# A change to a kernel

A Trainium2 kernel in raw Bass. Each change is traced through the code before it is run; then its result is given, and at the end why.

## The inputs

From the reference program:

~~~python
D_MODEL = 1024
BATCH = 1
SEQ = 256
DEPTH = 1
HEAD_DIM = 64
SCALE = HEAD_DIM ** -0.5
NEG_INF = -1e30
EPS = 1e-6
A_GROUPS = ((128, 1), (512, 4), (2048, 16))
A_HEADS_PER_GROUP = 4
A_HEADS = A_HEADS_PER_GROUP * len(A_GROUPS)
A_WIDTH = A_HEADS * HEAD_DIM
A_OUT = A_HEADS_PER_GROUP * HEAD_DIM
A_BLOCK = max(w // d for w, d in A_GROUPS)
LRU_WIDTH = D_MODEL // 2
LRU_BLOCKS = 8
LRU_BLOCK_DIM = LRU_WIDTH // LRU_BLOCKS
CONV_WIDTH = 4
LRU_C = 8.0
C_HEADS = 8
C_WIDTH = C_HEADS * HEAD_DIM
MOBA_BLOCK = 256
MOBA_TOPK = 3
MOBA_Q_CHUNK = 32
REL_BUCKETS = 32
REL_MAX_DIST = 2048
REL_HEADS = A_HEADS + C_HEADS
FFN_HIDDEN = -(-8 * D_MODEL // (3 * 256)) * 256
IN_SIZES = (A_WIDTH, A_WIDTH, A_WIDTH, LRU_WIDTH, LRU_WIDTH, C_WIDTH, C_WIDTH, C_WIDTH, 3 * D_MODEL)
IN_COLS = sum(IN_SIZES)
DEPTH_2 = 2
ROPE_THETA = 10000.0
Q_BLOCK = 128
A_HEADS_2 = 8
A_KV_HEADS = 2
A_WINDOW = 128
B_HEADS = 4
IDX_HEADS = 4
IDX_DIM = 64
IDX_TOPK_MAX = 256
C_HEADS_2 = 4
C_NOPE = 64
def setup_inputs(seed=0):
    out = dict(first_inputs(seed))
    for name, value in second_inputs(seed + 1).items():
        if name != "x":
            out[name + "_2"] = value
    return out
def setup_inputs(seed=0):
    import zlib
    import numpy as np
    out = dict(_drawn_inputs(seed))
    spreads = {}
    factors = {'lru_ba': 8.0,
     'lru_bx': 6.514,
     'attn_sinks_2': 5.63,
     'c_q_norm_g_2': 4.216,
     'c_kv_norm_g_2': 8.0}
    for name, (base, spread) in spreads.items():
        noise = np.random.default_rng([zlib.crc32(name.encode()), seed]).standard_normal(out[name].shape)
        drawn = base * np.exp(spread * noise) if base else spread * noise
        out[name] = jnp.asarray(drawn.astype(out[name].dtype))
    for name, factor in factors.items():
        out[name] = (out[name] * factor).astype(out[name].dtype)
    return out
~~~

## The kernel

This version passes the check below. Parts that the changes do not touch are left out, as marked.

~~~python
import math
from contextlib import ExitStack
import numpy as np
import concourse.bass as bass
from concourse import mybir
F32 = mybir.dt.float32
F32R = mybir.dt.float32r
ALU = mybir.AluOpType
ACT = mybir.ActivationFunctionType
AX = mybir.AxisListType
P = 128
S = 256
TT = S // P
D = 1024
# ... lines 15 to 30 left out
N_EXP, D_EXP = 16, 256
# ... lines 32 to 39 left out
TW = 2048
# ... lines 41 to 80 left out
        order.extend((kind, e, part) for part in range(parts_of(kind, e)))
# ... lines 82 to 102 left out
PAIR_ORDER = [key for key in RAW_ORDER if key[0] in "PQ"]
MOE_AT = {key: n for n, key in enumerate(MOE_ORDER)}
FIRST_LOOP = MOE_AT["B", 0, 1] + 1
RAW = 6
def moe_tile(l, kind, e, part=0):
# ... lines 108 to 112 left out
def raw_sequence():
    at, pair_at = {}, {}
    seq = []
    def add(slot, transfers, table, n):
        table[n] = len(seq)
        seq.append((slot, transfers, table is pair_at, n))
# ... lines 119 to 124 left out
        for i, (kind, e, part) in enumerate(RAW_ORDER):
            if kind in "PQ":
                add(i % RAW, 4 if kind == "P" else 2, pair_at, pair_tile(l, kind, e, part))
# ... lines 128 to 132 left out
def landed_at(i):
    return 16 * sum(transfers for slot, transfers, pair, n in RAW_SEQ[:i + 1] if slot == RAW_SEQ[i][0])
# ... lines 135 to 148 left out
OUT_BANK = (0, 6)
WARM = {0: 2, 1: 3, 9: 1, 10: 1, 11: 1, 12: 2}
def rel_bucket(dist):
    max_exact = REL_BUCKETS // 2
    d = np.maximum(dist, 0)
    df = np.maximum(d, 1).astype(np.float32)
    large = max_exact + (np.log(df / np.float32(max_exact)) / np.float32(math.log(REL_MAX / max_exact))
# ... lines 156 to 162 stand in the diff
    c = np.zeros((P, C_ALL), np.float32)
    c[:, C_ID:C_ID + P] = np.eye(P)
    delta = np.arange(P)[:, None] + P - np.arange(S)[None, :]
    c[:, C_MC:C_MC + S] = np.where(delta >= 0, 0, NEG)
    c[:, C_MA:C_MA + S] = np.where((delta >= 0) & (delta < 128), 0, NEG)
    pos = np.arange(S).astype(np.float32)
    for dim, cc, ss in ((64, C_CC, C_SS), (32, C_CC16, C_SS16)):
        inv = (1.0 / (10000.0 ** (np.arange(0, dim, 2, dtype=np.float32) / np.float32(dim)))).astype(np.float32)
        ang = pos[:, None] * inv[None, :]
# ... lines 172 to 184 stand in the diff
    for g, d in enumerate(DILATIONS):
        oh[REL_BUCKETS + g] = np.where((dist >= 0) & (dist % d == 0) & (dist <= N_BACK * d), 0, NEG)
    oh[REL_BUCKETS + 3] = np.where(dist >= 0, 0, NEG)
    ind = np.zeros((4, A_HEADS + C_HEADS), np.float32)
    for h in range(A_HEADS):
        ind[h // A_PER, h] = 1
    ind[3, A_HEADS:] = 1
    return {"shape_consts": c, "shape_buckets": oh, "shape_groups": ind}
def spread(ap, at, n):
    dims = [list(x) for x in ap.ap]
    dims.insert(at, [0, n])
    return bass.AP(ap.tensor, ap.offset, dims)
# ... lines 197 to 214 left out
def build(nc, I, out):
    with ExitStack() as ctx:
# ... lines 217 to 220 left out
        ps = ctx.enter_context(nc.psum_tensor("ps", [P, 8, 512], F32))
        def banks(a, b):
            return ps[:, a:b, :].rearrange("p a b -> p (a b)")
        raw = sb("raw", [P, 3, TW])
        whi = sb("whi", [P, 3, TW], F32R)
        wlo = sb("wlo", [P, 3, TW], F32R)
# ... lines 227 to 232 left out
        x_tok = sb("x_tok", [P, TT, D])
        cst = sb("cst", [P, C_ALL])
# ... lines 235 to 242 left out
        def carve(at, *shape):
            n = int(np.prod(shape))
            assert at + n <= arena_w
            v = arena[:, at:at + n]
            if len(shape) == 2:
                return v.rearrange("p (a b) -> p a b", a=shape[0])
            if len(shape) == 3:
                return v.rearrange("p (a b c) -> p a b c", a=shape[0], b=shape[1])
            return v
# ... lines 252 to 280 left out
        o0 = N_EXP * S
# ... lines 282 to 306 left out
        xg_hi = moe_r[:, 0:KD * SLOTS].rearrange("p (k s) -> p k s", k=KD)
        xg_lo = moe_r[:, KD * SLOTS:2 * KD * SLOTS].rearrange("p (k s) -> p k s", k=KD)
        m0 = o1 + 5376
        put = moe_r[:, m0:m0 + TT * SLOTS].rearrange("p (t s) -> p t s", t=TT)
        put_t = moe_r[:, m0 + 1280:m0 + 2048].rearrange("p (s t) -> p s t", s=3)
        hidden_pairs = carve(m0 + 768, 2, 2, P)
        xg_pairs = carve(m0 + 2048, KD, 64)
        g4_both = moe_r[:, m0 + 2560:m0 + 2576].rearrange("p (t k) -> p t k", t=TT)
# ... lines 315 to 335 stand in the diff
        inside = carve(m1 + 436, TT)
        raw_more = [carve(m1 + 440, TW), carve(2 * KD * SLOTS, TW), carve(2 * KD * SLOTS + TW, TW)]
        def raw_of(c, v=0):
            if isinstance(v, int) and raw_slot(c + 3 * v) >= 3:
                return raw_more[raw_slot(c + 3 * v) - 3]
            return raw[:, raw_slot(c + 3 * v) if isinstance(v, int) else c % 3, :]
        def raw_pair(n):
            return raw_more[pair_slot(n) - 3] if pair_slot(n) >= 3 else raw[:, pair_slot(n), :]
        xt_hi, xt_lo = (x[:, 0:8, :].rearrange("p a b -> p (a b)").rearrange("p (t d) -> p t d", t=TT) for x in (mix_hi, mix_lo))
        def by_rows(x, t):
            return x[:, t, :].rearrange("p (h j d) -> p h j d", h=2, j=4)
        def by_fours(x, t):
            return x[:, t, :].rearrange("p (h d j) -> p h j d", h=2, j=4)
# ... lines 349 to 358 left out
        def tiny(n):
# ... lines 360 to 363 left out
        st = tiny(24).rearrange("p (a b) -> p a b", a=2)
        mv = tiny(4).rearrange("p (a b) -> p a b", a=2)
        var = tiny(2)
        rstd = tiny(2)
        mhalf = tiny(4)
        negm = tiny(16).rearrange("p (a b) -> p a b", a=4)
        den = tiny(16).rearrange("p (a b) -> p a b", a=4)
        esink = tiny(16).rearrange("p (a b) -> p a b", a=4)
        rden = tiny(16).rearrange("p (a b) -> p a b", a=4)
        sinks = tiny(8)
        nsink = tiny(8)
        best = tiny(8)
        wi = tiny(8).rearrange("p (a b) -> p a b", a=2)
        cst4 = tiny(24).rearrange("p (a b) -> p a b", a=4)
        cvar = tiny(4)
        crstd = tiny(4)
        rbias = tiny(16)
        rt = [tiny(32).rearrange("p (a b) -> p a b", a=2) for _ in range(3)]
        rs = tiny(4)
# ... lines 383 to 385 left out
        bd_a = cst[:, 128:640].rearrange("p (c e) -> p c e", c=LC)
        bd_x = cst[:, 640:1152].rearrange("p (c e) -> p c e", c=LC)
# ... lines 388 to 401 left out
        tr_full, tr_hi, tr_lo = sem("tr_full"), sem("tr_hi"), sem("tr_lo")
# ... lines 403 to 433 left out
        rt_full, rt_exp, sc_turned, one_ready, counted, ord_ready, put_ready = (
            sem("rt_full"), sem("rt_exp"), sem("sc_turned"), sem("one_ready"), sem("counted"), sem("ord_ready"), sem("put_ready"))
        xt_h, xt_l, xg_full, xg_h, xg_l = sem("xt_h"), sem("xt_l"), sem("xg_full"), sem("xg_h"), sem("xg_l")
# ... lines 437 to 522 left out
        def _(sp):
            def room(i):
                pair, n = raw_user(i)
                if pair:
                    sp.wait_ge(pair_used, n + 1)
                elif n >= 0:
                    sp.wait_ge(hi_made, n + 1)
                    sp.wait_ge(lo_made, n + 1)
            def load(c, v, n, src):
                if not isinstance(v, int):
                    apart(sp, hi_made, v * 3 + (c - 2))
                    sp.wait_ge(lo_made, v * 3 + (c - 2))
# ... lines 535 to 539 left out
                sp.dma_start(d, src).then_inc(raw_in[raw_slot(c + 3 * v) if isinstance(v, int) else c % 3], 16)
            w_in = I["w_in"][0].rearrange("(k p) c -> p k c", p=P)
            for t in range(TT):
                sp.dma_start(x_tok[:, t, :], I["x"][0, t * P:(t + 1) * P, :]).then_inc(x_in[t], 16)
            for n, tile in enumerate(COL_TILES):
                load(n, 0, TW, w_in[:, :, tile * 256:(tile + 1) * 256])
            load(T_PA, 0, TW, I["p_a"][0].rearrange("(k p) c -> p k c", p=P))
            for j in range(2):
                load(T_PB + j, 0, TW, I["p_b"][0].rearrange("(k p) c -> p k c", p=P)[:, :, j * 512:(j + 1) * 512])
            for j in range(2):
                load(T_PC + j, 0, TW, I["p_c"][0].rearrange("(k p) c -> p k c", p=P)[:, :, j * 512:(j + 1) * 512])
            for j in range(4):
                load(T_WO + j, 0, TW, I["w_out"][0].rearrange("(a k p) c -> a p k c", k=2, p=P)[j])
            w_gu = I["w_gu"][0].rearrange("(k p) c -> p k c", p=P)
            w_dn = I["w_down"][0].rearrange("(a k p) c -> a p k c", k=2, p=P)
            load(T_FFN, 0, TW, w_gu[:, :, 0:256])
            load(T_FFN + 1, 0, TW, w_gu[:, :, FFN:FFN + 256])
            with sp.Fori(1, FFN_E) as e:
                load(T_FFN - 1, e, TW, w_gu[:, :, bass.ds(e * 256, 256)])
                load(T_FFN, e, TW, w_gu[:, :, bass.ds(e * 256 + FFN, 256)])
                load(T_FFN + 1, e, TW, w_dn[e - 1])
            load(T_FFN + 3 * FFN_E - 1, 0, TW, w_dn[FFN_E - 1])
# ... lines 562 to 567 left out
            def load_gate_up(n, row, k0, kk):
                room(RAW_AT[n])
                for i, w in enumerate(w_gate_up):
                    d = raw_of(n)[:, i * kk * 256:(i + 1) * kk * 256].rearrange("p (k c) -> p k c", k=kk)
                    sp.dma_start(d, w[row][:, k0 // 4, k0 % 4:k0 % 4 + kk, :]).then_inc(raw_in[raw_slot(n)], 16)
            for l in range(LAYERS):
# ... lines 574 to 578 left out
                for i, (j, c0, bank) in enumerate(L_SINGLES):
                    load(t0 + j, 0, TW, w_in2[l, :, :, c0:c0 + 256])
                    if i == 0:
                        load(t0 + J_UKV, 0, 512, I["w_ukv_2"][l])
                for j in range(4):
                    load(t0 + J_WO + j, 0, TW, w_o2[l * 4 + j])
                load(t0 + J_RT, 0, 128, w_rt)
                sp.wait_ge(o_ready, l * U_PER + (U_L0 + U_PER))
                if l == 0:
                    sp.dma_start(g_fin, rows_of(I["g_final"])).then_inc(g_in, 16)
                sp.dma_start(ln_g, rows_of(I["ln1_g_2"][l])).then_inc(gln_in, 16)
                sp.dma_start(ln_b, rows_of(I["ln1_b_2"][l])).then_inc(gln_in, 16)
                sp.wait_ge(tok_ready, l * 8 + 4)
                sp.dma_start(ln_g, rows_of(I["ln2_g_2"][l])).then_inc(gln_in, 16)
                sp.dma_start(ln_b, rows_of(I["ln2_b_2"][l])).then_inc(gln_in, 16)
                sp.wait_ge(ord_ready, l + 1)
                first = {}
# ... lines 596 to 602 stand in the diff
                    kk = 4 // parts_of(kind, e)
                    for part in range(parts_of(kind, e)):
                        load_gate_up(moe_tile(l, kind, e, part), row(e), 4 * half + kk * part, kk)
                def down(e):
                    c = D // parts_of("D", e)
                    for part in range(parts_of("D", e)):
                        load(moe_tile(l, "D", e, part), 0, 2 * c, w_d[row(e)][:, :, part * c:(part + 1) * c])
                def pair_in(x, i):
                    n = pair_tile(l, "P", x, i)
                    room(PAIR_AT[n])
                    for b in range(2):
                        for j, w in enumerate(w_gate_up):
                            d = raw_pair(n)[:, (2 * b + j) * 512:(2 * b + j + 1) * 512].rearrange("p (k c) -> p k c", k=2)
                            sp.dma_start(d, w[row(12 + 2 * x + b)][:, i // 2, i % 2 * 2:i % 2 * 2 + 2, :]).then_inc(raw_in[pair_slot(n)], 16)
                def pair_out(x, half):
                    n = pair_tile(l, "Q", x, half)
                    room(PAIR_AT[n])
                    for b in range(2):
                        d = raw_pair(n)[:, b * 1024:(b + 1) * 1024].rearrange("p (c d) -> p c d", c=2)
                        sp.dma_start(d, w_d[row(12 + 2 * x + b)][:, :, half * 512:half * 512 + 512]).then_inc(raw_in[pair_slot(n)], 16)
# ... lines 623 to 638 left out
            sp.wait_ge(tok_ready, 8 * LAYERS - 2)
            sp.dma_start(rows[:, 0, :], x_tok[:, 0, :]).then_inc(out_done, 16)
            for half in range(2):
                cols = slice(half * 512, half * 512 + 512)
                sp.wait_ge(tok_ready, 8 * LAYERS - 1 + half)
                sp.dma_start(rows[:, 1, cols], x_tok[:, 1, cols]).then_inc(out_done, 16)
            sp.wait_ge(out_done, 48)
        @block.gpsimd
        def _(pool):
# ... lines 648 to 684 left out
            pool.dma_start(cst[:, P:C_ALL], I["shape_consts"][:, P:C_ALL]).then_inc(c2_in, 16)
# ... lines 686 to 752 left out
        def _(pe):
# ... lines 754 to 822 left out
            def keep_warm(bank, n, rows=idle_rows):
                for _ in range(n):
                    pe.matmul(ps[:, bank, :].rearrange("p (a b) -> p a b", a=2), rows[:, 0, 0:P], rows, start=True, stop=True)
# ... lines 826 to 992 left out
            def experts(c0, v0, count):
                def gate_up(c, v, e):
                    first = isinstance(e, int) and e == 0
# ... lines 996 to 1014 left out
            for l in range(LAYERS):
# ... lines 1016 to 1052 left out
                else:
                    keep_warm(2, 4)
                    turn(x_tok, 0, l * 8 - 4, first_bank=2)
                    for half in range(2):
                        tile_ready(T_L + half, v)
                        for t in range(TT):
# ... lines 1059 to 1061 left out
                            x = half_columns(0, half, t, None, lambda: pe.wait_ge(tr_hi, l * 12 + 2 * t + half - 3),
                                             lambda: pe.wait_ge(tr_lo, l * 12 + 2 * t + half - 3))
# ... lines 1064 to 1160 left out
                def out_part(j, t, halves=(0, 1)):
# ... lines 1162 to 1166 left out
                    for half in halves:
                        d = slice(half * 512, half * 512 + 512)
# ... lines 1169 to 1175 left out
                def route(t, half, products):
                    n = T_L + J_RT
                    wh = whi[:, n % 3, 0:128].rearrange("p (k c) -> p k c", k=KD)
                    wl = wlo[:, n % 3, 0:128].rearrange("p (k c) -> p k c", k=KD)
                    m = slice(t * P, (t + 1) * P)
                    for k in range(4 * half, 4 * half + 4):
                        for i in products:
                            a, b = ((wh, act_hi), (wl, act_hi), (wh, act_lo))[i]
                            x = pe.matmul(ps[0:16, 4, m], a[:, k, :], b[:, k, m], start=k == 0 and i == 0, stop=k == KD - 1 and i == 2)
                    return x
                nu = l * U_PER + U_L0
                for i in range(U_PER + 3):
# ... lines 1188 to 1198 left out
                    if i in WARM:
                        keep_warm(2 if i == 1 else 3, WARM[i])
                    if 2 <= i < U_PER + 2:
                        turn_probs(unit_layer(i - 2), nu + (i - 2))
                    if i == U_PER + 2:
                        pe.wait_ge(tr_lo, l * 12 + 2)
# ... lines 1205 to 1212 left out
                turn_mix(1)
                out_part(0, 1)
                out_part(1, 1)
                pe.wait_ge(tr_lo, l * 12 + 4)
                for t in range(TT):
                    out_part(2, t)
                    out_part(3, t)
# ... lines 1220 to 1231 stand in the diff
                    pe.wait_ge(tr_lo, l * 12 + 7 + half)
                    x = route(1, half, (2,))
                x.then_inc(tile_used, 1)
                pe.wait_ge(rt_exp, l + 1)
# ... lines 1236 to 1256 stand in the diff
                    x.then_inc(xg_full, 1)
                def gather_gates():
                    pe.wait_ge(xg_l, l * KD + KD)
                    pe.wait_ge(g4_l, l + 1)
                    for q in range(3):
                        o = ps[:, KD - 1, SLOTS + q * 8:SLOTS + q * 8 + 8]
                        for t in range(TT):
                            x = pe.matmul(o, put[:, t, q * P:(q + 1) * P], g4_both[:, t, :], start=t == 0, stop=t == TT - 1)
                    x.then_inc(gsl_full, 1)
                def half_hidden(kind, p):
# ... lines 1267 to 1270 left out
                    for part in range(parts):
                        n = moe_tile(l, kind, e, part)
                        tile_ready(n)
                        wh = whi[:, n % 3, 0:TW // parts].rearrange("p (two k c) -> p two k c", two=2, k=kk)
                        wl = wlo[:, n % 3, 0:TW // parts].rearrange("p (two k c) -> p two k c", two=2, k=kk)
                        k0 = (0 if kind == "A" else 4) + part * kk
                        for i, q in enumerate((0, 1) if wide(e) else (e // 4 - 1,)):
# ... lines 1278 to 1283 left out
                            m = slice(q * P, (q + 1) * P)
# ... lines 1285 to 1303 left out
                    n = pair_tile(l, "P", x, i)
# ... lines 1305 to 1341 left out
                def down(p):
                    e = MOE_SEQ[p]
                    parts = parts_of("D", e)
                    first, last = run_begins(p), run_ends(p)
# ... lines 1346 to 1420 left out
        def _(act):
            link = Chain(act, act_seq)
            def split_hi(c, v=0, n=TW):
# ... lines 1424 to 1429 left out
                act.activation(whi[:, c % 3, 0:n], raw_of(c, v)[:, 0:n], ACT.Copy).then_inc(hi_made, 1)
            def turned_hi(n, dst, first_bank):
                for t in range(TT):
                    for half in range(2):
                        act.wait_ge(tr_full, n * 4 + (2 * t + half + 1))
                        act.activation(dst[:, 4 * half:4 * half + 4, t * P:(t + 1) * P],
                                       ps[:, first_bank + 2 * t + half, :].rearrange("p (k c) -> p k c", k=4), ACT.Copy).then_inc(tr_hi, 1)
# ... lines 1437 to 1450 left out
            def probs_out(u, n):
# ... lines 1452 to 1455 left out
                act.activation(pt[:, 0:m], banks(2, 4)[:, 0:m], ACT.Copy).then_inc(pt_ready, 1)
# ... lines 1457 to 1482 left out
            def evac(s):
# ... lines 1484 to 1514 left out
                act.activation(dst, src, ACT.Copy).then_inc(ring_free, 1)
            for s in range(N_COL):
# ... lines 1517 to 1522 left out
                if s == 4:
# ... lines 1524 to 1526 left out
                    act.activation(ext, ps[0:20, 7, :], ACT.Copy).then_inc(ext_sb, 1)
# ... lines 1528 to 1568 left out
            act.activation(mix_hi[:, 2:6, :], xc, ACT.Copy).then_inc(hb_hi, 1)
# ... lines 1570 to 1573 left out
            for j in range(2):
                act.wait_ge(m_ready, j + 1)
                act.activation(act_hi[:, 4 * j:4 * j + 4, :], merged[:, 4 * j:4 * j + 4, :], ACT.Copy).then_inc(m_hi, 1)
# ... lines 1577 to 1583 left out
            def experts(c0, v0, count):
# ... lines 1585 to 1589 left out
                def hidden(e, c, v, dst=hid_hi):
# ... lines 1591 to 1593 left out
                    act.activation(dst, f_t.rearrange("p (a b) -> p a b", a=2), ACT.Copy).then_inc(hid_h, 1)
# ... lines 1595 to 1615 left out
            for l in range(LAYERS):
# ... lines 1617 to 1629 left out
                def evac_pair(q, t):
# ... lines 1631 to 1639 left out
                    act.activation(dst, src, ACT.Copy).then_inc(ring_free, 1)
                def evac_single(i):
                    j, c0, bank = L_SINGLES[i]
                    act.wait_ge(tile_used, l * L_TILES + (T_L + j + 1))
                    act.activation(h[:, :, c0:c0 + 256], ps[:, bank, :].rearrange("p (a b) -> p a b", a=2), ACT.Copy).then_inc(ring_free, 1)
# ... lines 1645 to 1674 left out
                act.activation(mix_hi[:, 0:3, :], banks(2, 4)[:, 0:768].rearrange("p (a b) -> p a b", b=S), ACT.Copy)\
# ... lines 1676 to 1679 left out
                for t in range(TT):
                    act.activation(q_c[:, t, :], ps[:, 4 + t, 0:384], ACT.Copy).then_inc(ukv_sb, 1)
# ... lines 1682 to 1685 left out
                for t in range(TT):
                    act.activation(kv_c[:, t, :], ps[:, 6 + t, :], ACT.Copy).then_inc(ukv_sb, 1)
# ... lines 1688 to 1693 left out
                def mix_turned(half):
                    for t in range(TT):
                        act.wait_ge(tr_full, (l * 3) * 4 + (2 * half + t + 1))
                        act.activation(mix_hi[:, 4 * half:4 * half + 4, t * P:(t + 1) * P],
                                       ps[:, MIX_BANK[half][t], :].rearrange("p (k c) -> p k c", k=4), ACT.Copy).then_inc(tr_hi, 1)
# ... lines 1699 to 1714 left out
                    if i == U_PER:
                        mix_turned(0)
                mix_turned(1)
                for j in range(13, 15):
                    split(j)
                for t in range(TT):
                    for half in range(2):
# ... lines 1722 to 1730 stand in the diff
                    for part in range(parts_of(kind, e)):
                        split_hi(moe_tile(l, kind, e, part), 0, TW // parts_of(kind, e))
                def gathered(k):
                    act.wait_ge(xg_full, l * KD + k + 1)
                    act.activation(xg_pairs[:, k, :], ps[:, k, 2 * P:2 * P + 64], ACT.Copy)
                    act.activation(xg_hi[:, k, 0:2 * P], ps[:, k, 0:2 * P], ACT.Copy).then_inc(xg_h, 1)
                def silu(p):
# ... lines 1738 to 1745 left out
                def hidden(p):
                    act.wait_ge(m_turned, l * N_RUN + p + 1)
                    n = 2 if wide(MOE_SEQ[p]) else 1
                    act.activation(hs_hi[:, 0:n, :, :].rearrange("p s c q -> p (s c q)"), ps[:, 2, 0:n * 256], ACT.Copy)\
                        .then_inc(m_hi2, 1)
                def silu_pair(x):
                    act.wait_ge(pair_used, pair_tile(l, "P", x, 3) + 1)
                    act.activation(pair_silu_at, ps[:, PAIR_BANK, 0:256], ACT.Silu).then_inc(pair_silu, 1)
                def hidden_pair(x):
                    act.wait_ge(pair_turned, l * 2 + x + 1)
                    act.activation(hidden_pairs[:, x, :, :].rearrange("p c q -> p (c q)"), ps[:, 2, 0:256], ACT.Copy).then_inc(pair_hidden, 1)
                def out_rows(g):
# ... lines 1758 to 1762 left out
                    act.activation(xg_hi[:, :, g * P:(g + 1) * P], banks(b, b + 2).rearrange("p (k d) -> p k d", d=P),
                                   ACT.Copy).then_inc(y_hi, 1)
# ... lines 1765 to 1770 left out
                for n in range(FIRST_LOOP, len(MOE_ORDER) + 3):
# ... lines 1772 to 1776 left out
                    if n < len(MOE_ORDER):
                        split_hi(T_L + l * L_TILES + J_MOE + n, 0, TW // parts_of(*MOE_ORDER[n][0:2]))
# ... lines 1779 to 1796 left out
        def _(dve):
# ... lines 1798 to 1810 left out
            def turned_lo_half(n, t, half, first_bank=0):
                dve.wait_ge(tr_hi, n * 4 + (2 * t + half + 1))
                a = (slice(None), slice(4 * half, 4 * half + 4), slice(t * P, (t + 1) * P))
                dve.tensor_tensor(act_lo[a], ps[:, first_bank + 2 * t + half, :].rearrange("p (k c) -> p k c", k=4), act_hi[a].bitcast(F32),
                                  ALU.subtract).then_inc(tr_lo, 1)
            def half_of(half):
                return slice(half * 512, half * 512 + 512)
            def logits(u, n, lk):
# ... lines 1819 to 1821 left out
                p, slot = probs_at(u), u["slot"]
# ... lines 1823 to 1825 left out
                if u.get("kind") == "A":
                    j0, j1 = u["pairs"]
                    lk(ins)
                    top = negm[:, slot, 0:m].rearrange("p (b j) -> p b j", b=2)
# ... lines 1830 to 1833 left out
            def outs(u, n, lk):
                dve.wait_ge(pv_full, n + 1)
                slot = u["slot"]
# ... lines 1837 to 1867 left out
            for s in range(N_COL):
# ... lines 1869 to 1927 left out
                if s == 29:
# ... lines 1929 to 1934 left out
                    for b in range(3):
                        a = (0, 6, 8)[b]
                        dve.wait_ge(ot_hi, b + 1)
                        dve.tensor_tensor(mix_lo[:, a:a + 2, :].rearrange("p a (t q) -> p (a t) q", q=P),
                                          backward(ps[:, (2, 3, 6)[b], :].rearrange("p (a q) -> p a q", q=P)),
                                          mix_hi[:, a:a + 2, :].bitcast(F32).rearrange("p a (t q) -> p (a t) q", q=P),
                                          ALU.subtract).then_inc(ot_lo, 1)
# ... lines 1942 to 1944 left out
            dve.tensor_tensor(mix_lo[:, 2:6, :], xc, mix_hi[:, 2:6, :].bitcast(F32), ALU.subtract).then_inc(hb_lo, 1)
# ... lines 1946 to 1953 left out
            for i, (c, b0) in enumerate(((T_PB, 4), (T_PB + 1, 6), (T_PC, 0), (T_PC + 1, 2))):
# ... lines 1955 to 1964 left out
                else:
                    ins.then_inc(m_ready, 1)
                    dve.wait_ge(m_hi, half + 1)
                    dve.tensor_tensor(act_lo[:, 4 * half:4 * half + 4, :], m, act_hi[:, 4 * half:4 * half + 4, :].bitcast(F32),
                                      ALU.subtract).then_inc(m_lo, 1)
# ... lines 1970 to 2002 left out
            def experts(c0, v0, count):
# ... lines 2004 to 2021 left out
                def hidden(e, hi=hid_hi, lo=hid_lo):
                    dve.wait_ge(hid_h, e + 1)
                    dve.tensor_tensor(lo, f_t.rearrange("p (a b) -> p a b", a=2), hi.bitcast(F32), ALU.subtract).then_inc(hid_l, 1)
# ... lines 2025 to 2053 left out
            def layer(l, last):
# ... lines 2055 to 2107 left out
                dve.tensor_tensor(mix_lo[:, 0:3, :], banks(2, 4)[:, 0:768].rearrange("p (a b) -> p a b", b=S),
                                  mix_hi[:, 0:3, :].bitcast(F32), ALU.subtract).then_inc(cn_lo, 1)
# ... lines 2110 to 2119 left out
                lk(dve.tensor_scalar(mask_b[:, :], pick[:, :], SEL, 1e30, ALU.is_equal, ALU.mult))
                for o, w in ((0, S), (S, P)):
                    lk(dve.scalar_tensor_tensor(out=mask_b[:, o:o + w], in0=mask_b[:, o:o + w], scalar=NEG,
                                                in1=cst[:, C_MC + S - w:C_MC + S], op0=ALU.add, op1=ALU.add))
                split(10)
                def mix_turned(half):
                    for t in range(TT):
                        dve.wait_ge(tr_hi, (l * 3) * 4 + (2 * half + t + 1))
                        m = mix_lo[:, 4 * half:4 * half + 4, t * P:(t + 1) * P]
                        dve.tensor_tensor(m, ps[:, MIX_BANK[half][t], :].rearrange("p (k c) -> p k c", k=4),
                                          mix_hi[:, 4 * half:4 * half + 4, t * P:(t + 1) * P].bitcast(F32), ALU.subtract).then_inc(tr_lo, 1)
# ... lines 2131 to 2142 left out
                if l == 0:
                    dve.wait_ge(g_in, 16)
                    for t in range(TT):
                        lk(dve.scalar_tensor_tensor(out=x_tok[:, t, :], in0=x_tok[:, t, :], scalar=rstd[:, t:t + 1], in1=g_fin,
                                                    op0=ALU.mult, op1=ALU.mult))
                split(13)
                def layer_norm(t, parts=2, only=None):
                    for part in range(parts) if only is None else only:
                        c = slice(part * D // parts, (part + 1) * D // parts)
                        lk(dve.scalar_tensor_tensor(out=x_tok[:, t, c], in0=x_tok[:, t, c], scalar=mv[:, t, 0:1], in1=ln_g[:, c],
                                                    op0=ALU.subtract, op1=ALU.mult))
                        dve.scalar_tensor_tensor(out=x_tok[:, t, c], in0=x_tok[:, t, c], scalar=rstd[:, t:t + 1], in1=ln_b[:, c],
                                                 op0=ALU.mult, op1=ALU.add).then_inc(tok_ready, 2 // parts)
                def add_scaled(t, half, bank):
                    x = x_tok[:, t, half_of(half)]
                    return dve.scalar_tensor_tensor(out=x, in0=x, scalar=ALPHA, in1=ps[:, bank + half, :], op0=ALU.mult, op1=ALU.add)
                def add_plain(t, half, bank):
                    x = x_tok[:, t, half_of(half)]
                    return dve.tensor_tensor(x, x, ps[:, bank + half, :], ALU.add)
                for t in range(TT):
                    for half in range(2):
                        if t and half:
                            dve.wait_ge(tile_used, l * L_TILES + (T_L + J_WO + 4))
                        else:
                            dve.wait_ge(row_out, l * 3 + 2 * t + half + 1)
                        lk(add_scaled(t, half, OUT_BANK[t]))
                        stats(lk, t, half)
                    spread_of(lk, t, EPS_LN, False)
# ... lines 2171 to 2239 stand in the diff
                                                in1=spread(flat(one_g), 2, 4), op0=ALU.is_lt, op1=ALU.mult))
                    lk(dve.tensor_tensor(gates_t, gates_t, sc, ALU.mult))
                    lk(dve.tensor_reduce(rs[:, 0:2], gates_t, AX.X, ALU.add))
                    lk(dve.reciprocal(rs[:, 0:2], rs[:, 0:2]))
                    lk(dve.tensor_tensor(gates_t, gates_t, spread(rs[:, 0:2], 2, N_EXP), ALU.mult))
                    lk(dve.tensor_reduce(g4, gates_t.rearrange("p t (g k) -> p t k g", k=4), AX.X, ALU.add))
                    dve.tensor_copy(g4_hi, g4).then_inc(g4_h, 1)
                    dve.wait_ge(g4_h, l + 1)
                    dve.tensor_tensor(g4_lo, g4, g4_hi.bitcast(F32), ALU.subtract).then_inc(g4_l, 1)
                    lk(dve.tensor_tensor(gsl[:, 0:TT, :], g4, spread(inside, 2, 4), ALU.mult))
                def split(kind, e, parts=(0, 1)):
                    for part in parts:
                        split_lo(moe_tile(l, kind, e, part), 0, TW // parts_of(kind, e))
                def gathered(k):
                    dve.wait_ge(xg_h, l * KD + k + 1)
                    dve.tensor_tensor(xg_lo[:, k, 0:2 * P], ps[:, k, 0:2 * P], xg_hi[:, k, 0:2 * P].bitcast(F32), ALU.subtract).then_inc(xg_l, 1)
# ... lines 2256 to 2263 left out
                def hidden(p):
# ... lines 2265 to 2267 left out
                    dve.tensor_tensor(w(hs_lo), ps[:, 2, 0:n * 256], w(hs_hi).bitcast(F32), ALU.subtract).then_inc(m_lo2, 1)
# ... lines 2269 to 2272 left out
                def out_rows(g):
                    b = DOWN_BANKS[GROUP_BANK[g]]
                    m = slice(g * P, (g + 1) * P)
                    dve.wait_ge(y_hi, l * 3 + Y_PLACE[g])
                    dve.tensor_tensor(xg_lo[:, :, m], banks(b, b + 2).rearrange("p (k d) -> p k d", d=P),
                                      xg_hi[:, :, m].bitcast(F32), ALU.subtract).then_inc(y_lo, 1)
# ... lines 2279 to 2287 left out
                def gathered_gates():
                    dve.wait_ge(gsl_full, l + 1)
                    dve.tensor_reduce(gsl[:, 2:5, :], ps[:, KD - 1, SLOTS:SLOTS + 24].rearrange("p (q two k) -> p q k two", q=3, two=2),
                                      AX.X, ALU.add).then_inc(gsl_sb, 1)
# ... lines 2292 to 2373 left out
~~~

## The check

Each version is built for the chip and then run in the instruction-level simulator with its race detector on. The run must end, and the outputs must be finite and agree with the reference within bounds. A version can fail by a data race, a semaphore race, a deadlock, NaN or inf, wrong values, a read of memory that it has not written, or a refusal by the build. The simulator fills memory that was never written with NaN and refuses most reads of bytes that still belong to an earlier tile.

## Change 1, to the kernel above

~~~diff
--- before.py
+++ after.py
@@ -156,7 +156,7 @@
                          * np.float32(REL_BUCKETS - max_exact)).astype(np.int32)
     return np.where(d < max_exact, d, np.minimum(large, REL_BUCKETS - 1))
 C_ID, C_MC, C_MA, C_CC, C_SS, C_CC16, C_SS16, C_TRI, C_G8 = 0, 128, 384, 640, 768, 896, 960, 1024, 1040
-C_SGN, C_ONE, C_UP, C_SLOT = 1048, 1152, 1280, 1408
+C_FOUR, C_UP, C_SLOT = 1152, 1280, 1408
 SLOTS = 3 * P
 C_ALL = C_SLOT + SLOTS
 def shape_constants():
@@ -172,13 +172,12 @@
         co, si = np.cos(ang), np.sin(ang)
         c[:, cc:cc + 2 * dim] = np.concatenate([co, co], 1).reshape(TT, P, dim).transpose(1, 0, 2).reshape(P, -1)
         c[:, ss:ss + 2 * dim] = np.concatenate([-si, si], 1).reshape(TT, P, dim).transpose(1, 0, 2).reshape(P, -1)
-    c[:, C_TRI:C_TRI + 16] = (np.arange(4)[None, :] < np.arange(4)[:, None]).astype(np.float32).reshape(-1)
-    c[:, C_G8:C_G8 + 8] = np.tile(np.arange(4), 2)
-    c[:, C_SGN:C_SGN + 8] = np.repeat([-1, 1], 4)
-    c[:, C_ONE:C_ONE + P] = 1
-    c[:, C_UP:C_UP + P] = np.arange(P)[:, None] < np.arange(P)[None, :]
+    c[:, C_TRI:C_TRI + 16] = np.where(np.arange(4)[None, :] < np.arange(4)[:, None], -np.finfo(np.float32).tiny, 0).reshape(-1)
+    c[:, C_G8:C_G8 + 8] = np.concatenate([np.arange(4), np.full(4, -4096)]) / (4 * P)
+    c[:, C_FOUR:C_FOUR + P] = 4
+    c[:, C_UP:C_UP + P] = 4 * (np.arange(P)[:, None] < np.arange(P)[None, :])
     slot = np.arange(SLOTS)
-    c[:, C_SLOT:C_SLOT + SLOTS] = S + np.where(slot < 2 * P + 64, slot, slot - 64)
+    c[:, C_SLOT:C_SLOT + SLOTS] = 4 * (S * (1 + slot // P) + np.where(slot < 2 * P + 64, slot % P, slot % P - 64))
     dist = S - 1 - np.arange(2 * S)
     oh = np.zeros((REL_BUCKETS + 4, 2 * S), np.float32)
     oh[:REL_BUCKETS] = (rel_bucket(dist)[None] == np.arange(REL_BUCKETS)[:, None]) & (dist >= 0)[None]
@@ -315,21 +314,19 @@
         g4_hi, g4_lo = g4_both[:, :, 0:4], g4_both[:, :, 4:8]
         m1 = m0 + 2576
         gt8 = carve(m1, 128)
-        eq8 = carve(m1 + 128, 128)
         cnt8 = carve(m1 + 256, 32)
-        sel_b = carve(m1 + 288, TT, N_EXP)
+        pair_sums = carve(m1 + 288, 8, 4)
+        more_sums = carve(m1 + 440 + TW + 38, 8, 2)
         gsum = carve(m1 + 320, 8)
-        cntg = carve(m1 + 328, 8)
         one_g = carve(m1 + 336, TT, 4)
         gates_t = carve(m1 + 344, TT, N_EXP)
         g4 = carve(m1 + 376, TT, 4)
-        key = carve(m1 + 440 + TW, 8)
+        key_sb = carve(m1 + 440 + TW, 8)
         sorted_key = carve(m1 + 440 + TW + 8, 8)
         above = carve(m1 + 440 + TW + 16, 4, 4)
         rank = carve(m1 + 440 + TW + 32, 4)
         gsl_pair = carve(m1 + 440 + TW + 36, 2)
-        vec8 = carve(m1 + 392, 8).bitcast(mybir.dt.int32)
-        at_g = carve(m1 + 400, 4)
+        vec8 = carve(m1 + 392, 8).bitcast(mybir.dt.uint32)
         place = carve(m1 + 404, TT, 4)
         pos = carve(m1 + 412, TT)
         gsl = carve(m1 + 416, 5, 4)
@@ -596,7 +593,7 @@
                 def row(e):
                     g = e // 4
                     if g not in first:
-                        first[g] = sp.value_load(vec8[0:1, 2 * g:2 * g + 1], min_val=0, max_val=3)
+                        first[g] = sp.value_load(vec8[0:1, g:g + 1], min_val=0, max_val=3)
                     return first[g] * 4 + (l * N_EXP + e % 4)
                 def gate_up(e, half):
                     kind = "AB"[half]
@@ -1220,12 +1217,12 @@
                 turn(x_tok, 0, l * 8, True)
                 keep_warm(5, 6)
                 tile_ready(T_L + J_RT, v)
-                for half in range(2):
-                    pe.wait_ge(tr_lo, l * 12 + 5 + half)
-                    route(0, half, (0, 1, 2))
+                pe.wait_ge(tr_lo, l * 12 + 5)
+                route(0, 0, (0, 1, 2))
                 keep_warm(5, 4)
                 turn(x_tok, 1, l * 8, True)
-                keep_warm(5, 2)
+                pe.wait_ge(tr_lo, l * 12 + 6)
+                route(0, 1, (0, 1, 2))
                 for half in range(2):
                     pe.wait_ge(tr_hi, l * 12 + 7 + half)
                     route(1, half, (0, 1))
@@ -1236,21 +1233,23 @@
                 for t in range(TT):
                     x = pe.transpose(ps[:, 5, t * 16:(t + 1) * 16], gt_sb[:, t * P:(t + 1) * P], ident[0:16, 0:16])
                 x.then_inc(sc_turned, 1)
-                keep_warm(7, 12)
+                fours, upper = cst[:, C_FOUR:C_FOUR + P], cst[:, C_UP:C_UP + P]
+                group_key = ps[:, 6, 8:16].rearrange("p (a g) -> p a g", a=2)
+                keep_warm(7, 6)
+                pe.matmul(group_key, fours, cst[:, C_G8:C_G8 + 8].rearrange("p (a g) -> p a g", a=2), start=True, stop=False)
                 pe.wait_ge(one_ready, l + 1)
-                ones, upper = cst[:, C_ONE:C_ONE + P], cst[:, C_UP:C_UP + P]
-                pe.matmul(ps[:, 5, 32:36], ones, one_g[:, 0, :], start=True, stop=False)
-                pe.matmul(ps[:, 5, 32:36], ones, one_g[:, 1, :], start=False, stop=True).then_inc(counted, 1)
+                pe.matmul(group_key, fours, spread(one_g[:, 0, :], 1, 2), start=False, stop=False)
+                pe.matmul(group_key, fours, spread(one_g[:, 1, :], 1, 2), start=False, stop=True).then_inc(counted, 1)
                 pe.matmul(ps[:, 6, 0:8], upper, one_g.rearrange("p t g -> p (t g)"), start=True, stop=False)
-                pe.matmul(ps[:, 6, 4:8], ones, one_g[:, 0, :], start=False, stop=True).then_inc(counted, 1)
+                pe.matmul(ps[:, 6, 4:8], fours, one_g[:, 0, :], start=False, stop=True).then_inc(counted, 1)
                 xk_hi, xk_lo = (x.rearrange("p t (k d) -> p t k d", k=KD) for x in (xt_hi, xt_lo))
-                keep_warm(7, 10)
+                keep_warm(7, 6)
                 pe.wait_ge(put_ready, l + 1)
-                pe.wait_ge(xt_l, l * 3 + 2)
+                pe.wait_ge(xt_l, l * 4 + 2)
                 n = 2 * P + 64
                 for k in range(KD):
                     if k == KD // 2:
-                        pe.wait_ge(xt_l, l * 3 + 3)
+                        pe.wait_ge(xt_l, l * 4 + 4)
                     for t in range(TT):
                         pe.matmul(ps[:, k, 0:n], xk_hi[:, t, k, :], put[:, t, 0:n], start=t == 0, stop=False)
                         x = pe.matmul(ps[:, k, 0:n], xk_lo[:, t, k, :], put[:, t, 0:n], start=False, stop=t == TT - 1)
@@ -1722,9 +1721,11 @@
                         act.wait_ge(tr_full, (l * 3 + 1) * 4 + (2 * t + half + 1))
                         act.activation(act_hi[:, 4 * half:4 * half + 4, t * P:(t + 1) * P],
                                        ps[:, 2 * t + half, :].rearrange("p (k c) -> p k c", k=4), ACT.Copy).then_inc(tr_hi, 1)
-                    act.activation(by_rows(xt_hi, t), by_fours(x_tok, t), ACT.Copy).then_inc(xt_h, 1)
+                    if t == 0:
+                        act.activation(by_rows(xt_hi, t), by_fours(x_tok, t), ACT.Copy).then_inc(xt_h, 1)
                 act.wait_ge(tile_used, l * L_TILES + (T_L + J_RT + 1))
                 act.activation(gt_sb, ps[0:16, 4, 0:S], ACT.Exp, scale=-1.0).then_inc(rt_exp, 1)
+                act.activation(by_rows(xt_hi, 1), by_fours(x_tok, 1), ACT.Copy).then_inc(xt_h, 1)
                 act.wait_ge(rt_exp, l + 1)
                 act.activation(rt[2][0:16, 0, 0:1], gt_sb[:, 0:1], ACT.Silu)
                 def split(kind, e):
@@ -2171,69 +2172,61 @@
                     if t == 0:
                         split(14)
                     else:
-                        for part in range(2):
-                            turned_lo_half(l * 3 + 1, 0, part)
+                        turned_lo_half(l * 3 + 1, 0, 0)
                     dve.wait_ge(gln_in, l * 64 + 32)
                     dve.wait_ge(rstd_ready, l * 4 + 7 + t)
                     layer_norm(t, 1 + t)
+                turned_lo_half(l * 3 + 1, 0, 1)
                 for half in range(2):
                     turned_lo_half(l * 3 + 1, 1, half)
                 def rest_of(t, halves):
                     dve.wait_ge(xt_h, l * 2 + t + 1)
                     dve.tensor_tensor(by_rows(xt_lo, t)[:, halves, :, :], by_fours(x_tok, t)[:, halves, :, :],
                                       by_rows(xt_hi, t)[:, halves, :, :].bitcast(F32), ALU.subtract).then_inc(xt_l, 1)
-                rest_of(0, slice(0, 2))
+                rest_of(0, slice(0, 1))
                 dve.wait_ge(sc_turned, l + 1)
                 sc, bi, _ = rt
                 lk(dve.tensor_scalar(sc, ps[:, 5, 0:32].rearrange("p (t e) -> p t e", t=TT), 1.0, None, ALU.add))
                 lk(dve.reciprocal(sc, sc))
                 lk(dve.tensor_tensor(bi, sc, spread(rbias, 1, TT), ALU.add))
                 tri = cst[:, C_TRI:C_TRI + 16].rearrange("p (j k) -> p j k", k=4)
-                def beaten(val, n):
-                    gt = gt8[:, 0:16 * n].rearrange("p (g j k) -> p g j k", j=4, k=4)
-                    eq = eq8[:, 0:16 * n].rearrange("p (g j k) -> p g j k", j=4, k=4)
+                def beaten(val, n, test):
+                    less = gt8[:, 0:16 * n].rearrange("p (g j k) -> p g j k", j=4, k=4)
                     v3 = val.rearrange("p (g k) -> p g k", k=4)
-                    vk, vj = spread(v3, 2, 4), spread(v3, 3, 4)
-                    dve.tensor_tensor(gt, vk, vj, ALU.is_gt)
-                    lk(dve.tensor_tensor(eq, vk, vj, ALU.is_equal))
-                    lk(dve.tensor_tensor(eq, eq, spread(tri, 1, n), ALU.mult))
-                    lk(dve.tensor_tensor(gt, gt, eq, ALU.add))
-                def ranks(n, r):
-                    lk(dve.tensor_reduce(r, gt8[:, 0:16 * n].rearrange("p (a k) -> p a k", k=4), AX.X, ALU.add))
+                    lk(dve.tensor_tensor(less, spread(v3, 2, 4), spread(v3, 3, 4), ALU.subtract))
+                    lk(dve.tensor_tensor(less, less, spread(tri, 1, n), test))
+                def over(n, r, how):
+                    return dve.tensor_reduce(r, gt8[:, 0:16 * n].rearrange("p (a k) -> p a k", k=4), AX.X, how)
                 flat = lambda x: x.rearrange("p t e -> p (t e)")
-                b4 = flat(bi).rearrange("p (g a b) -> p g a b", a=2, b=2)
-                top, both = (x.rearrange("p (g a) -> p g a", a=2) for x in (flat(sel_b)[:, 0:16], flat(sel_b)[:, 16:32]))
-                dve.tensor_tensor(top, b4[:, :, :, 0], b4[:, :, :, 1], ALU.max)
-                lk(dve.tensor_tensor(both, b4[:, :, :, 0], b4[:, :, :, 1], ALU.add))
-                dve.tensor_tensor(gsum, top[:, :, 0], top[:, :, 1], ALU.add)
-                lk(dve.tensor_tensor(cntg, both[:, :, 0], both[:, :, 1], ALU.max))
-                lk(dve.tensor_tensor(gsum, gsum, cntg, ALU.max))
-                beaten(gsum, 2)
-                ranks(2, cntg)
-                dve.tensor_scalar(flat(one_g), cntg, 0.5, None, ALU.is_lt).then_inc(one_ready, 1)
+                b4 = flat(bi).rearrange("p (g k) -> p g k", k=4)
+                dve.tensor_tensor(pair_sums[:, :, 0:3], b4[:, :, 0:3], b4[:, :, 1:4], ALU.add)
+                dve.tensor_tensor(pair_sums[:, :, 3:4], b4[:, :, 0:1], b4[:, :, 3:4], ALU.add)
+                lk(dve.tensor_tensor(more_sums, b4[:, :, 0:2], b4[:, :, 2:4], ALU.add))
+                lk(dve.tensor_tensor(pair_sums[:, :, 0:2], pair_sums[:, :, 0:2], more_sums, ALU.max))
+                lk(dve.tensor_reduce(gsum, pair_sums, AX.X, ALU.max))
+                beaten(gsum, 2, ALU.is_le)
+                over(2, flat(one_g), ALU.min).then_inc(one_ready, 1)
                 rest_of(1, slice(0, 1))
                 dve.wait_ge(counted, l * 2 + 1)
-                lk(dve.scalar_tensor_tensor(out=key.rearrange("p (a b) -> p a b", a=2), in0=spread(ps[:, 5, 32:36], 1, 2), scalar=4.0,
-                                            in1=cst[:, C_G8:C_G8 + 8].rearrange("p (a b) -> p a b", a=2), op0=ALU.mult, op1=ALU.add))
-                lk(dve.max(sorted_key, key))
-                lk(dve.tensor_copy(vec8, sorted_key))
-                dve.tensor_scalar(vec8, vec8, 3, None, ALU.bitwise_and).then_inc(ord_ready, 1)
-                dve.wait_ge(ord_ready, l + 1)
-                lk(dve.tensor_tensor(above, spread(key[:, 0:4], 1, 4), spread(key[:, 0:4], 2, 4), ALU.is_gt))
+                keys = ps[:, 6, 8:16]
+                dve.tensor_copy(key_sb, keys)
+                lk(dve.max(sorted_key, keys))
+                dve.max_index(vec8, sorted_key, key_sb).then_inc(ord_ready, 1)
+                lk(dve.tensor_tensor(above, spread(key_sb[:, 0:4], 1, 4), spread(key_sb[:, 0:4], 2, 4), ALU.is_gt))
                 lk(dve.tensor_reduce(rank, above, AX.X, ALU.add))
-                lk(dve.scalar_tensor_tensor(out=at_g, in0=rank, scalar=1.0, in1=rank, op0=ALU.min, op1=ALU.add))
                 dve.wait_ge(counted, l * 2 + 2)
-                lk(dve.scalar_tensor_tensor(out=place, in0=spread(at_g, 1, TT), scalar=float(P),
+                lk(dve.scalar_tensor_tensor(out=place, in0=spread(rank, 1, TT), scalar=4.0 * S,
                                             in1=ps[:, 6, 0:8].rearrange("p (t g) -> p t g", t=TT), op0=ALU.mult, op1=ALU.add))
                 lk(dve.tensor_tensor(place, place, one_g, ALU.mult))
                 lk(dve.tensor_reduce(pos, place, AX.X, ALU.add))
                 for t in range(TT):
                     ins = dve.tensor_scalar(put[:, t, :], cst[:, C_SLOT:C_SLOT + SLOTS], pos[:, t:t + 1], None, ALU.is_equal)
                 ins.then_inc(put_ready, 1)
-                rest_of(1, slice(1, 2))
-                dve.tensor_scalar(inside, pos, float(S), None, ALU.is_lt)
-                beaten(flat(bi), 8)
-                ranks(8, cnt8)
+                for t in range(TT):
+                    rest_of(t, slice(1, 2))
+                dve.tensor_scalar(inside, pos, 4.0 * S, None, ALU.is_lt)
+                beaten(flat(bi), 8, ALU.is_gt)
+                lk(over(8, cnt8, ALU.add))
                 def gates():
                     g3 = flat(gates_t).rearrange("p (g k) -> p g k", k=4)
                     lk(dve.scalar_tensor_tensor(out=g3, in0=cnt8.rearrange("p (g k) -> p g k", k=4), scalar=1.5,
~~~

### Trace

1. Hunks in order.
   - Constants: `C_ONE` becomes `C_FOUR` (value 4), `C_UP` is scaled by 4, `C_TRI` holds -tiny or 0, `C_G8` holds (0..3, then -4096 four times)/512, `C_SLOT` is rescaled, and `C_SGN` goes.
   - Carves: `eq8`, `sel_b`, `cntg`, `key` and `at_g` go. `pair_sums` is at m1+288, `more_sums` at m1+440+TW+38, `key_sb` replaces `key`, and `vec8` is uint32.
   - SP: reads `vec8[0:1, g:g+1]`.
   - PE router: `route(0, 1)` moves behind `turn(x_tok, 1, ...)`.
   - PE counting: the group key is built in `ps[:, 6, 8:16]`; before, the counts were in bank 5, columns 32:36. `xt_l` waits use stride 4.
   - ACT: the t=1 copy into `xt_hi` moves behind the Exp.
   - DVE: `turned_lo_half` order, `rest_of` in four pieces, new ranking, `max` plus `max_index`, new `place`.

2. Constants against `place`. A token of rank r with prefix q gets r * 4 * 256 + 4q. `C_SLOT` gives 1024 + 4s for slots 0..127, 2048 + 4s for the next 128, and 3072 + 4s for slots 256..319, with 320..383 repeating them as before. The old values were 256, 384 and 512 plus the count. Rank 1 has at most 128 tokens, rank 2 at most 85 and rank 3 at most 64, so each prefix fits. `inside` tests pos < 1024, which is rank 0. The prefix uses `upper` = 4 and `fours`, so q is scaled by 4. The arithmetic agrees.

3. Carves. `pair_sums` takes 32 floats, m1+288..320, and ends where `gsum` starts. `more_sums` takes 16, from +38 to +54 past m1+440+TW; `gsl_pair` ends at +38. The arena width and any other user above +38 are left out. Growth is 64 bytes per partition, guarded by the assert in `carve`. No printed line collides.

4. Ranking. `less[g,j,k] = v_k - v_j`. With `is_le` against tri, k<j needs v_k - v_j <= -tiny, a strict win over lower indices; k>=j needs <= 0. The `min` over k is 1 only for the first maximum. At k=j, 0 <= 0 holds. With `is_gt`, k<j counts v_k >= v_j, k=j gives 0 > 0, which is false, and k>j counts strict ones. That is the old stable rank. `spread(tri, 1, n)` is [P,n,4,4] and matches. The six pair sums are 01, 12, 23, 03, and 02, 13 in `more_sums`; their maximum is the top-two sum. `lk` on the third add follows the first two on the same FIFO engine, before the max reads them.

5. Is `one_g` safe to read? `over(2, ...)` increments `one_ready` at completion. PE waits for it, then increments `counted`, and DVE waits for `counted` before multiplying by `one_g`. This closes through the PE.

6. Key value. 128 * 4 * g/512 = g, and 128 * 4 * (-8) = -4096. Adding 4 * count to both halves gives g + 4 * count for four distinct keys and at most -3072 for the others. The sorted first four have indices 0..3, so `vec8[g]` is inside `max_val=3`. `above` on `key_sb[:, 0:4]` ranks the same way. `max` needs eight values and has eight. The copy into `key_sb` precedes `max`, whose `lk` also covers it before `max_index` and `above`. SP waits on `ord_ready`, attached to `max_index`. The dropped DVE wait on `ord_ready` guarded a self read of `vec8` that no longer exists.

7. Router order. DVE now does tr_lo 5 (t=0, half 0), layer norm of t=1, then 6, 7, 8. PE waits 5, routes half 0, turns t=1 (which needs the layer norm), waits 6 and routes half 1. DVE's lo half 1 needs only tr_hi 6, from the first turn. There is no cycle. The t=1 turn uses banks 2 and 3 while DVE may read bank 1. ACT then writes `act_hi` columns 128..255 while `route(0, 1)` reads 0..127. Bank 4 keeps t=0 whole before t=1 begins with start. Clean.

8. `xt_l`. Increments: `rest_of(0, first)` 1, `rest_of(1, first)` 2, then 3 and 4. PE waits 2 before k=0 and 4 at k=4; k=0..3 lie in the h=0 half. Layer 1 needs 6 and 8, and the stride is 4. ACT's second `xt_h` follows Exp; DVE waits for it only after `one_ready`, and Exp does not depend on that. Clean.

9. Bank 6. What orders the DVE reads of the keys against the PE? The PE queue issues:
   - `pe.matmul(group_key, fours, ..., start=False, stop=True).then_inc(counted, 1)` into bank 6, columns 8:16;
   - `pe.matmul(ps[:, 6, 0:8], upper, ..., start=True, stop=False)`;
   - `pe.matmul(ps[:, 6, 4:8], fours, ..., stop=True).then_inc(counted, 1)`.

   For l=0, `counted` = 1 comes from the first line. No wait stands between it and the next two matmuls. DVE runs `dve.wait_ge(counted, l * 2 + 1)`, then `dve.tensor_copy(key_sb, keys)` and `dve.max(sorted_key, keys)`, both reading `ps[:, 6, 8:16]`. Only later comes `dve.wait_ge(counted, l * 2 + 2)`.

10. Is that harmless because the columns are disjoint? The Trainium skill's page "PSUM — Partial Sum Buffer" states that a TensorE write and a VectorE read in one bank and quadrant at the same time raise PSUM_COLLISION, even at disjoint columns, and asks for a guard by bank. Both sides use all 128 partitions, so every quadrant is shared. Before the change the key counts were in bank 5 and the prefix in bank 6, so this pair did not exist.

11. Can something else order it? `rest_of(1, slice(0, 1))` sits between `one_ready` and the key read and takes some time, but it waits on `xt_h` from ACT, which says nothing about the two prefix matmuls. It is a delay, not an ordering. The data would survive in a byte view: start clears bits of bank 6, not data, and the key group is already complete. `[6, 4:8]` then adds on bits set by the upper matmul.

12. First key matmul before `one_ready`. The last DVE reads of bank 6 are the t=1 residual adds, before the layer norm that the t=1 turn waits for. Ordered. `keep_warm(7, 6)` uses bank 7, likewise free.

13. Weighing. Values, counts and waits agree everywhere printed. The one fault found is the unordered bank 6 pair: PE prefix writes against DVE key reads, between `counted` 1 and 2. A detector working by bytes or by actual overlap in time could miss it; one that asks for an order per bank meets it in the first layer. The forecast is a data race of the bank conflict kind, with a pass as the rival.

Verdict before the run: it fails with a data race (chance of passing: 40 in 100).

### Result

The version failed with a data race.

~~~text
PsumBankConflict: PSUM bank conflict (core 0): DVE READ(ps) and the earlier PE WRITE(ps) both use PSUM bank 6, partitions 0-31, and nothing orders them: the earlier instruction is PE instruction #3716 and engine DVE is only synchronized with PE instructions through #3714.
Prior Instruction I-4844 :  PE Matmult out=[dt.float32@ps_set+3076:[[4096, 128], [1, 4]]] in=[dt.float32@arena_set+15456:[[17936, 128], [1, 4]], dt.float32@cst_set+1152:[[1792, 128], [1, 128]]] start_tensor_calc=False stop_tensor_calc=True tile_size=(128, 128) tile_position=(0, 0)  update:S[counted]++1
Current Instruction I-9627 : DVE TensorCopy wait:S[counted]>=1 out=[dt.float32@arena_set+17608:[[17936, 128], [1, 8]]] in=[dt.float32@ps_set+3080:[[4096, 128], [1, 8]]] 
~~~

## Trying a fix

Steps 9 and 10 found this fault: I-9627 is `dve.tensor_copy(key_sb, keys)`, released at `counted` 1 by PE #3714; PE #3716 (I-4844) is the `fours` matmul into `ps[:, 6, 4:8]`. The bank read needs the second increment, which #3716 itself makes.

~~~diff
--- before.py
+++ after.py
@@ -2208,5 +2208,5 @@
                 over(2, flat(one_g), ALU.min).then_inc(one_ready, 1)
                 rest_of(1, slice(0, 1))
-                dve.wait_ge(counted, l * 2 + 1)
+                dve.wait_ge(counted, l * 2 + 2)
                 keys = ps[:, 6, 8:16]
                 dve.tensor_copy(key_sb, keys)
@@ -2215,5 +2215,4 @@
                 lk(dve.tensor_tensor(above, spread(key_sb[:, 0:4], 1, 4), spread(key_sb[:, 0:4], 2, 4), ALU.is_gt))
                 lk(dve.tensor_reduce(rank, above, AX.X, ALU.add))
-                dve.wait_ge(counted, l * 2 + 2)
                 lk(dve.scalar_tensor_tensor(out=place, in0=spread(rank, 1, TT), scalar=4.0 * S,
                                             in1=ps[:, 6, 0:8].rearrange("p (t g) -> p t g", t=TT), op0=ALU.mult, op1=ALU.add))
~~~

Moving the wait for `l * 2 + 2` ahead of the copy puts both prefix matmuls before every DVE read of bank 6. PE needs nothing further from DVE between the two increments, so no cycle arises, and its next write to the bank waits for `put_ready`. Counts and space stay unchanged. What remains is a fault hidden behind this one: an arena user above `more_sums`, or how the build and the check treat `max_index` and the two tests against tiny. Chance of passing: 84 in 100.

The patched version passed the check.

The run confirms that awaiting `counted` at `l * 2 + 2` before the key reads clears the message; the patched version was not run on a chip. The patch cures the fault. It gives up the overlap of the copy, `max`, `max_index` and the `above` ranking with the two prefix matmuls. Removing the later wait, by then redundant, was not run alone.

## Why change 1 failed

The rule is the one on the Trainium skill's PSUM page: order TensorE writes and VectorE reads by bank and quadrant, whatever the columns. Before the change, bank 5 held the key counts while the prefix matmuls wrote bank 6, so one `counted` increment was enough for the key read. On a chip an overlap of the two would raise the collision error, and the colliding read mostly returns wrong data; how often they overlap was not run.

The trace in hindsight. The forecast was right, by the right cause. Steps 9 and 10 decided it, and step 11 rightly held that `rest_of(1, slice(0, 1))` delays DVE but does not order it behind the prefix matmuls.

Step 6 is false where it says the dropped wait "guarded a self read of `vec8` that no longer exists". In the old code the last printed DVE access to `vec8` was the `bitwise_and` that raised `ord_ready`; the instruction behind the wait read `key`. The slip changed nothing.

The result settles step 13's doubt about the kind of check: this one asks for an order per bank, not per byte. Step 3 leaned on left-out lines for the arena above +38; the patched version keeps those carves and passed.

To carry over. When a PSUM result moves into a bank that other matmuls of the same stage write, check that every matmul into that bank and the reader's quadrants is ordered against the read, even at disjoint columns: either the reader's wait covers it, or it waits for the read to finish.
